# A change to a kernel

A Trainium2 kernel in raw Bass. Each change is traced through the code before it is run; then its result is given, and at the end why.

## The inputs

From the reference program:

~~~python
D_MODEL = 2048
BATCH = 1
SEQ = 256
DEPTH = 1
MEM_LEN = 256
MIX_W = D_MODEL
LRU_W = MIX_W // 4
LRU_BLOCKS = 4
LRU_CONV = 4
LRU_C = 8.0
ML_W = 3 * MIX_W // 8
ML_HEADS = 4
ML_DH = ML_W // ML_HEADS
ML_QKV_BLOCK = 4
ML_CONV = 4
ML_CHUNK = 128
MO_W = MIX_W - LRU_W - ML_W
MO_HEADS = 6
MO_DH = MO_W // MO_HEADS
MOBA_BLOCK = 256
MOBA_TOPK = 3
MOBA_Q_CHUNK = 16
XA_HEADS = 4
XA_DH = 128
XA_W = XA_HEADS * XA_DH
RMS_EPS = 1e-6
LN_EPS = 1e-5
NEG_INF = -1e30
SPLIT_SIZES = (LRU_W, LRU_W, ML_W, ML_W, ML_W, ML_HEADS, ML_HEADS, MO_W, MO_W, MO_W, MO_W)
IN_COLS = sum(SPLIT_SIZES)
SPLIT_POINTS = tuple(int(v) for v in np.cumsum(SPLIT_SIZES)[:-1])
DEPTH_2 = 2
GRID_W = 64
CTX_LEN = 256
N_MIXERS = 2
N_POOL_LAYERS = (DEPTH_2 + N_MIXERS - 1) // N_MIXERS
N_MLA_LAYERS = DEPTH_2 // N_MIXERS
POOL_WIDTH = D_MODEL
POOL_GROUPS = 4
POOL_GROUP_DIM = POOL_WIDTH // POOL_GROUPS
POOL_WINDOWS = (2, 4, 8, 16)
MLA_HEADS = 16
Q_LORA_RANK = 512
KV_LORA_RANK = 512
Q_BLOCK = 128
def setup_inputs(seed=0):
    out = dict(first_inputs(seed))
    for name, value in second_inputs(seed + 1).items():
        if name != "x":
            out[name + "_2"] = value
    return out
def setup_inputs(seed=0):
    import zlib
    import numpy as np
    out = dict(_drawn_inputs(seed))
    spreads = {}
    factors = {'mix_norm_g': 2.87,
     'lru_ba': 8.0,
     'lru_bx': 8.0,
     'ml_conv_b': 5.031,
     'ml_bi': 64.0,
     'ml_norm_g': 7.864,
     'xa_norm_g': 8.0,
     'mem_norm_g': 8.0,
     'ada_b_2': 3.274,
     'pool_b_grp_2': 8.0,
     'mla_q_norm_2': 3.429}
    for name, (base, spread) in spreads.items():
        noise = np.random.default_rng([zlib.crc32(name.encode()), seed]).standard_normal(out[name].shape)
        drawn = base * np.exp(spread * noise) if base else spread * noise
        out[name] = jnp.asarray(drawn.astype(out[name].dtype))
    for name, factor in factors.items():
        out[name] = (out[name] * factor).astype(out[name].dtype)
    return out
~~~

## The kernel

This version passes the check below. Parts that the changes do not touch are left out, as marked.

~~~python
from contextlib import ExitStack
import numpy as np
import concourse.bass as bass
from concourse import mybir
F32 = mybir.dt.float32
F32R = mybir.dt.float32r
ACT = mybir.ActivationFunctionType
ALU = mybir.AluOpType
AX = mybir.AxisListType
P = 128
T = 256
D = 2048
KD = D // P
GW = 512
KC = 4
# ... lines 16 to 18 left out
class Product:
    def __init__(self, name, w, chunks, groups, tiles, seqs, kind, k_groups=1, stride=GW, width=None, pack=None,
                 half=0, src="xs", dest=None, col0=0, korder=None, banks=8, first=None):
        self.name, self.w = name, w
        self.chunks = chunks
        self.groups = groups
        self.tiles = tiles
        self.seqs = seqs
        self.kind = kind
        self.stride = stride
        self.width = width or tiles * P
        self.pack = pack
        self.half = half
        self.src = src
        self.dest = dest
        self.col0 = col0
        self.korder = korder or list(range(chunks))
        self.banks = banks
        self.first = first
        self.primed = 0
        self.two_sums = kind == "sum1"
RINGS = {8: [0, 1, 2, 3, 5, 6, 7], 5: [0, 1, 2, 3, 7], 6: [0, 1, 2, 3, 6, 7], 4: [0, 1, 2, 3]}
def plan(steps):
    chunk = tile = turn = 0
    banks = 8
    count = {"dve": 0, "act": 0}
    last = {}
    for p in steps:
        p.chunk0, p.tile0 = chunk, tile
        p.freed = "act" if p.kind in ("copy1", "copy2", "grp", "gain1", "gain2") else "dve"
        p.free0 = count[p.freed]
# ... lines 50 to 52 left out
        if p.banks != banks:
            turn, banks = 0, p.banks
        if p.first is not None:
            turn = p.first
        for i in range(p.groups):
            for n in range(p.tiles):
                if p.banks == 2:
                    bank = 2 * (i % 2) + n // 2
                    count[p.freed] += 1
                    p.bank[i, n], p.bank_wait[i, n] = bank, None if n % 2 else last.get(bank)
# ... lines 63 to 68 left out
                p.bank[i, n], p.bank_wait[i, n] = bank, last.get(bank)
                last[bank] = (p.freed, count[p.freed])
    return chunk
VECTORS = [
# ... lines 73 to 87 left out
    of = {
        "mem_g": a["mem_norm_g"][0], "mix_g": a["mix_norm_g"][0], "c": a["c_2"][0], "c_ctx": a["c_ctx_2"],
        "lru_conv_w": a["lru_conv_w"][0], "xa_g": a["xa_norm_g"][0], "final_g": a["final_norm_g"],
        "pre0": a["pre_norm_2"][0], "ada_b0": a["ada_b_2"][0], "ada_b1": a["ada_b_2"][1], "pre1": a["pre_norm_2"][1],
        "post0": a["post_norm_2"][0], "post1": a["post_norm_2"][1], "pool_b": a["pool_b_grp_2"][0],
        "pool_s": a["pool_scale_2"][0], "ml_conv_w": a["ml_conv_w"][0], "ml_conv_b": a["ml_conv_b"][0],
# ... lines 94 to 103 left out
LX, LZ, U, O, Z, G = 40, 44, 48, 54, 60, 66
XAK, XAV = 32, 36
CT0 = 16
YT0 = 32
KT, KTOK = 67, 73
MIXED = [16 + n for n in range(16)] + [67, 68, 69, 70, 48, 49, 50, 51]
# ... lines 110 to 112 left out
class Steps:
    def __init__(self, sem, order):
        self.sem, self.order, self.done = sem, {key: n + 1 for n, key in enumerate(order)}, 0
        self.chain = None
    def inc(self, ins, *key):
        self.done += 1
        assert self.order[key] == self.done, (key, self.order[key], self.done)
        ins.then_inc(self.sem, 1)
        if self.chain:
            self.chain.wait_ge(self.sem, self.done)
    def wait(self, eng, *key):
        eng.wait_ge(self.sem, self.order[key])
def build(nc, a, out):
    w_in, w_out = a["w_in"][0], a["w_out"][0]
    wq, wkv, wo = a["xa_wq"][0], a["xa_wkv"][0], a["xa_wo"][0]
# ... lines 128 to 136 stand in the diff
    xo = Product("xo", wo, 1, 4, 4, 1, "add1", src="ps", dest=0, banks=6)
    pu = [Product(f"pu{g}", pw_in, 4, 1, 4, 2, "copy2", dest=("pool_u", g), col0=g * GW, banks=6) for g in range(4)]
    pg = [Product(f"pg{g}", a["pool_w_grp_2"][0][g], 1, 1, 4, 2, "grp", src="ps", dest=("y", 4 * g), banks=6) for g in range(4)]
    pgate = [Product(f"pgate{g}", pw_in, 4, 1, 4, 2, "gate2", dest=("y", 4 * g), col0=D + g * GW, banks=6) for g in range(4)]
    po = Product("po", pw_out, 4, 4, 4, 2, "gain2", src="mixed", dest=("y", 0), korder=[3, 2, 1, 0], banks=6)
    ckv = Product("ckv", mw_in, 4, 1, 4, 2, "copy2", dest=("y", 4), col0=GW, banks=6)
    kr = Product("kr", mw_in, 4, 1, 1, 2, "copy2", dest=("kr", 0), col0=2 * GW, width=64, pack="twice", banks=6)
# ... lines 144 to 150 left out
    uq = [Product(f"uq{j}", mw_uq, 1, 1, 3, 1, "copy1", half=1, width=384, pack="heads", col0=384 * j, dest=Q_SETS[j % 2], banks=4)
          for j in range(8)]
    ukv = [Product(f"ukv{j}", mw_ukv, 1, 1, 4, 2, "copy2", src="ps", col0=GW * j, dest=KV_SETS[j % 2], banks=4) for j in range(8)]
    mo = Product("mo", mw_out, 4, 4, 2, 1, "token", width=GW, banks=4)
    pool_chain = [pu[3], pu[2], pg[3], pu[1], pg[2], pu[0], pg[1], pgate[3], pg[0], pgate[2], pgate[1], pgate[0], po]
    products = [kv, win_a, win_b, win_c, mixa, mixo, xq, xo] + pool_chain + [cq, mg01, mg2, ckv, kr, mg3]
    for j in range(8):
# ... lines 158 to 168 stand in the diff
    STRIP0, STRIP1, FIRST_ROWS = 28, 76, 64
    SPARSE[po] = {(i, j): 2 if (i, j) < (3, 2) else 0 for i in range(4) for j in range(4)}
    UNITS, unit = {}, 0
    for p in products:
        for key in [(p.name, i, j) for i in range(p.groups) for j in range(p.chunks)]:
            n = SPARSE[p].get(key[1:], 0) if p in SPARSE else ada.get(p, 0)
            UNITS[key] = list(range(unit, unit + n))
# ... lines 176 to 179 left out
    ctx = ExitStack()
    with ctx:
        def sb(name, shape, dt=F32):
            return ctx.enter_context(nc.sbuf_tensor(name, shape, dt))
        def sem(name):
            return ctx.enter_context(nc.semaphore(name))
        all_steps = []
        def steps(name, order):
            st = Steps(sem(name), order)
            all_steps.append((name, st))
            return st
        BIG = sb("big", [P, NB, T])
# ... lines 192 to 204 left out
        PV = sb("vectors", [P, 3 * P])
        place = vector_places()
        V = {name: PV[:, place[name]:place[name] + n] for name, n in VECTORS}
        MODS = sb("modulations", [P, 6, KD])
        SC = sb("silu_c", [P, 2, KD])
        ident = sb("ident", [P, P])
        ones = sb("ones", [P, P])
        RST = sb("rstd", [P, T])
        small = sb("small", [P, 64])
        CQ_BIAS = sb("latent_query_bias", [P, 4])
        EPS = small[:, 60:61]
        EPSLN = small[:, 61:62]
        EPSSQ = small[:, 62:63]
        PB = [ctx.enter_context(nc.psum_tensor(f"bank{i}", [P, 512], F32)) for i in range(8)]
        raw_ready = [[sem(f"raw_ready{n}{h}") for h in range(2)] for n in range(2)]
        hi_ready, lo_ready, chunk_done, tile_done = sem("hi_ready"), sem("lo_ready"), sem("chunk_done"), sem("tile_done")
        dve_freed, act_freed = sem("bank_freed_dve"), sem("bank_freed_act")
        gate_ready, resid = sem("gate_ready"), sem("residual_step")
        ada_loaded = [sem("ada_loaded0"), sem("ada_loaded1")]
        ada_summed, rows_moved, rows_turned = sem("ada_summed"), sem("ada_rows_moved"), sem("ada_rows_turned")
        gate_rows_in = sem("gate_rows_in")
        ada_link = sem("ada_link")
        strips_done, strip_columns = sem("ada_strips_done"), sem("strip_columns")
# ... lines 228 to 234 stand in the diff
        def spare(n):
            return XSF[:, n // 2, n % 2, T:2 * T]
        SMALL = PSF[:, :, :, :].rearrange("p k a t -> p (k a t)")
        blockmask, mlmask = spare(19)[:, 0:P], spare(19)[:, P:2 * P]
        block = ctx.enter_context(nc.Block())
        def sp_chunk(sp, p, i, j):
            c = p.chunk0 + p.chunks * i + j
            slot = c % 2
            cols = slice(p.col0 + p.stride * i, p.col0 + p.stride * i + p.width)
            for h in range(2):
                if c >= 2:
                    sp.wait_ge(lo_ready, 2 * (c - 2) + h + 1)
                row = (p.korder[j] * KC + 2 * h) * P
                src = p.w[row:row + 2 * P, cols].rearrange("(k p) n -> p k n", p=P)
                sp.dma_start(RAW[:, slot, 2 * h:2 * h + 2, 0:p.width], src).then_inc(raw_ready[slot][h], 16)
# ... lines 250 to 256 left out
        def sp_unit(sp, u):
            part, us = u % 8, u % 2
            if u >= 2 and in_strips(u - 2):
                sp.wait_ge(strips_done, (u - 2 - STRIP0) // 2 + 1)
            elif u >= 2:
                sp.wait_ge(ada_link, links(u - 1))
            layer, m = divmod(u // 8, 12)
            src = a["ada_w_2"][layer, 2 * part * P:2 * (part + 1) * P, GW * m:GW * (m + 1)]
            sp.dma_start(ARAW[:, us], src.rearrange("(k p) n -> p k n", p=P)).then_inc(ada_loaded[us], 16)
# ... lines 266 to 279 left out
        def act_high(act, p, i, j):
            c = p.chunk0 + p.chunks * i + j
            slot = c % 2
            for h in range(2):
                act.wait_ge(raw_ready[slot][h], 16 * (c // 2 + 1))
                if c >= 2:
                    act.wait_ge(chunk_done, 2 * (c - 2) + h + 1)
                ks = slice(2 * h, 2 * h + 2)
                for view in packed(p):
                    ins = nc.scalar.activation(view(HI[:, slot, ks, :], False), view(RAW[:, slot, ks, :], True), ACT.Copy)
                ins.then_inc(hi_ready, 1)
        def dve_low(dve, p, i, j):
            c = p.chunk0 + p.chunks * i + j
            slot = c % 2
            for h in range(2):
                dve.wait_ge(hi_ready, 2 * c + h + 1)
                ks = slice(2 * h, 2 * h + 2)
                for view in packed(p):
                    ins = nc.vector.tensor_sub(view(LO[:, slot, ks, :], False), view(RAW[:, slot, ks, :], True),
                                               view(HI[:, slot, ks, :], False).bitcast(F32))
                ins.then_inc(lo_ready, 1)
# ... lines 301 to 305 left out
        def dest_ap(p, i, n):
# ... lines 307 to 310 left out
            if isinstance(p.dest, tuple):
                where, t0 = p.dest
# ... lines 313 to 325 left out
        def act_evac(act, p, i, only=None):
            for n in range(p.tiles) if only is None else [only]:
                if p.kind == "copy1":
                    wait_tile(act, p, i, n)
                    nc.scalar.activation(dest_ap(p, i, n), PB[p.bank[i, n]][:, 0:T], ACT.Copy).then_inc(act_freed, 1)
                elif p.kind == "copy2":
# ... lines 332 to 334 left out
                    if p.dest[0] == "pool_u":
                        if p.dest[1] < 3:
                            act.wait_ge(split_lo, splits[f"pp{p.dest[1] + 1}"] + n + 1)
                        src = src.rearrange("p (s t) -> p s t", s=2)
                        d = d[:, :, 8:8 + T]
                    nc.scalar.activation(d, src, ACT.Copy).then_inc(act_freed, 1)
                elif p.kind == "grp":
# ... lines 342 to 345 left out
                    nc.scalar.activation(dest_ap(p, i, n), PB[p.bank[i, n]][:, :], ACT.Identity,
                                         bias=PBS[:, k:k + 1], scale=V["pool_s"][:, k:k + 1]).then_inc(act_freed, 1)
                elif p.kind == "gain2":
# ... lines 349 to 352 left out
                    for q in range(2):
                        nc.scalar.activation(d[:, q * T:(q + 1) * T], bank[:, q * T:(q + 1) * T], ACT.Copy,
                                             scale=MODS[:, 4 + q, k:k + 1])
                    if k >= 3:
                        po_dve.wait(act, "s", k - 2)
                    nc.scalar.activation(ACC2 if k == 0 else SQ2[k % 2], bank[:, :], ACT.Square).then_inc(act_freed, 1)
# ... lines 359 to 368 left out
        def dve_evac(dve, p, i, only=None):
            for n in range(p.tiles) if only is None else [only]:
                d = dest_ap(p, i, n)
                if p.kind == "sum1":
                    wait_tile(dve, p, i, n)
                    both = PB[p.bank[i, n]][:, :].rearrange("p (s t) -> p t s", s=2)
                    nc.vector.tensor_reduce(d, both, AX.X, ALU.add).then_inc(dve_freed, 1)
                if p.kind == "gate1":
                    dve.wait_ge(gate_ready, p.gate0 + p.tiles * i + n + 1)
                    nc.vector.tensor_tensor(d, d, PB[p.bank[i, n]][:, 0:T], ALU.mult).then_inc(dve_freed, 1)
                elif p.kind == "add1":
                    wait_tile(dve, p, i, n | 1 if p.banks == 2 else n)
                    nc.vector.tensor_tensor(d, own_half(p, PB[p.bank[i, n]], n), d, ALU.add).then_inc(dve_freed, 1)
                elif p.kind == "root1":
                    wait_tile(dve, p, i, n)
                    nc.vector.tensor_tensor(d, PB[p.bank[i, n]][:, 0:T], RM if p is kv else RST[:, :], ALU.mult).then_inc(dve_freed, 1)
                elif p.kind == "latent1":
                    wait_tile(dve, p, i, n)
                    bank = PB[p.bank[i, n]]
                    nc.vector.tensor_copy(CQ_BIAS[:, n:n + 1], bank[:, T:T + 1])
                    nc.vector.tensor_tensor(d, bank[:, 0:T], RX, ALU.mult).then_inc(dve_freed, 1)
                elif p.kind == "gate2":
                    dve.wait_ge(gate_ready, p.gate0 + n + 1)
                    nc.vector.tensor_tensor(GT(p, n), GT(p, n), PB[p.bank[i, n]][:, :], ALU.mult).then_inc(dve_freed, 1)
                    dve.wait_ge(dve_freed, p.free0 + n + 1)
                    nc.vector.tensor_tensor(d, GT(p, n), d, ALU.mult).then_inc(resid, 1)
        def dve_unit(dve, u):
# ... lines 396 to 402 left out
            for k in range(2):
                for v in range(sides):
                    if (part == 0 or u == STRIP1) and k == 0:
                        ins = nc.vector.tensor_scalar(ACC[:, v], ARAW[:, us, k], SC[:, v, 2 * part:2 * part + 1], None, ALU.mult)
                    else:
                        dve.wait_ge(ada_link, links(u) + sides * k + v + 1 - sides)
                        ins = nc.vector.scalar_tensor_tensor(ACC[:, v], ARAW[:, us, k],
                                                             SC[:, v, 2 * part + k:2 * part + k + 1], ACC[:, v],
                                                             ALU.mult, ALU.add)
                    ins.then_inc(ada_link, 1)
        def dve_ada(dve, p, i, j):
            for u in UNITS[p.name, i, j]:
                if not in_strips(u):
                    dve_unit(dve, u)
# ... lines 417 to 422 stand in the diff
                nc.vector.tensor_copy(ZC[:, :, 11 + 12 * v:12 + 12 * v], SC[:, v, :].unsqueeze(2)).then_inc(strip_columns, 1)
            nc.vector.tensor_tensor(SUM4[:, :], ident[:, 0:24], ident[:, 32:56], ALU.add).then_inc(strip_columns, 1)
            for n in range(2):
                dve.wait_ge(strip_columns, 4 + n)
                nc.vector.tensor_tensor(SUM4[:, :], SUM4[:, :], ident[:, 64 + 32 * n:88 + 32 * n], ALU.add).then_inc(strip_columns, 1)
# ... lines 428 to 460 left out
        def act_rows(act, turn):
# ... lines 462 to 465 left out
            nc.scalar.activation(ROWS[turn][0:rows_, :], PB[4][0:rows_, :], ACT.Copy).then_inc(rows_moved, 1)
# ... lines 467 to 471 left out
        def pool_gate_rows(pool):
            pool.wait_ge(chunk_done, 2 * (mg3.chunk0 + mg3.chunks))
            for q in range(4):
                bias = a["ada_b_2"][1:2, 2 * D + GW * q:2 * D + GW * (q + 1)]
                gain = a["post_norm_2"][1:2, GW * q:GW * (q + 1)]
                pool.dma_start(GATE_BIAS[q], halves(bias).to_broadcast([P, 2, T])).then_inc(gate_rows_in, 16)
                pool.dma_start(GATE_GAIN[q], halves(gain).to_broadcast([P, 2, T])).then_inc(gate_rows_in, 16)
# ... lines 479 to 495 left out
        def pe_block(pe, p, i, j, n, k):
# ... lines 497 to 500 left out
            first, last = j == 0 and k == 0, j == p.chunks - 1 and k == KC - 1
# ... lines 502 to 519 left out
        def pe_chunk(pe, p, i, j, slab=None):
            c = p.chunk0 + p.chunks * i + j
            for h in range(2):
                pe.wait_ge(lo_ready, 2 * c + h + 1)
                for n in range(p.tiles):
                    if j == 0 and h == 0:
                        pe_bank(pe, p, i, n)
                    for k in (2 * h, 2 * h + 1):
                        ins = pe_block(pe, p, i, j, n, k)
                    if n == p.tiles - 1:
                        ins.then_inc(chunk_done, 1)
                    elif h == 1 and j == p.chunks - 1:
                        ins.then_inc(tile_done, 1)
            if slab is not None:
                pe_modulation(pe, slab)
# ... lines 535 to 576 left out
        def slab_after(p, i, j):
            done = [u for u in UNITS[p.name, i, j] if (u % 2 == 0 if in_strips(u) else u % 8 == 7 or u == STRIP0 - 1)]
            return done[0] if done else None
# ... lines 580 to 600 left out
        def act_product(act, p, former=None, last=True):
            for i in range(p.groups):
                for j in range(p.chunks):
                    if unprimed(p, i, j):
                        act_high(act, p, i, j)
                    if j == 0 and i:
                        act_evac(act, p, i - 1)
                    elif j == 0 and former:
                        act_evac(act, former, former.groups - 1)
            if last:
                act_evac(act, p, p.groups - 1)
        def dve_product(dve, p, former=None):
            for i in range(p.groups):
                for j in range(p.chunks):
                    if unprimed(p, i, j):
                        dve_low(dve, p, i, j)
                    if former and i == 0 and j == 0:
                        dve_evac(dve, former, former.groups - 1)
                    if p is win_a and i and j == 0:
                        dve_evac(dve, win_a, i - 1)
                    dve_ada(dve, p, i, j)
        def pe_product(pe, p, ready=None):
            for i in range(p.groups):
                for j in range(p.chunks):
                    if i == 0 and ready:
                        ready(pe, j)
# ... lines 627 to 636 stand in the diff
            act.wait_ge(loaded[h], 16)
            return nc.scalar.activation(rows[:, h], rows[:, h], ACT.Square, accum_out=sums[:, h:h + 1])
        def row_diagonal(diag, sums, h):
            return nc.vector.tensor_scalar(diag[:, h * P:(h + 1) * P], ident[:, :], sums[:, h:h + 1], None, ALU.mult)
        def src_tiles(n, k, count=1):
            t0, st = n["src"]
# ... lines 643 to 647 left out
        def act_norm_high(act, n, first=0, last=None):
            for k in range(first, n["nk"] if last is None else last):
                act.wait_ge(hf_ready, n["hf0"] + k + 1)
                if n["shift"] is None:
                    nc.scalar.activation(n["dst"](k, 0), hf_tile(n, k), ACT.Copy).then_inc(xh_ready, 1)
                else:
                    nc.scalar.activation(n["dst"](k, 0), hf_tile(n, k), ACT.Identity, bias=n["shift"](k)).then_inc(xh_ready, 1)
        def dve_operand(dve, n, first, last):
            def low(k):
                dve.wait_ge(xh_ready, n["xh0"] + k + 1)
                hf, hi, lo = hf_tile(n, k), n["dst"](k, 0).bitcast(F32), n["dst"](k, 1)
                if n["shift"] is None:
                    nc.vector.tensor_sub(lo, hf, hi).then_inc(xs_ready, 1)
                else:
                    nc.vector.scalar_tensor_tensor(lo, hf, n["shift"](k), hi, ALU.add, ALU.subtract).then_inc(xs_ready, 1)
# ... lines 663 to 665 left out
                nc.vector.scalar_tensor_tensor(hf_tile(n, k), src_tiles(n, k), n["gain"](k), n["rst"],
                                               ALU.mult, ALU.mult).then_inc(hf_ready, 1)
# ... lines 668 to 694 left out
        sc_act = sem("silu_c_sigmoid")
        def dve_setup(dve):
            setup.inc(nc.vector.memset(ones[:, :], 1.0), "ones")
            setup.inc(nc.vector.memset(EPS, RMS_EPS), "eps")
            setup.inc(nc.vector.memset(EPSLN, LN_EPS), "epsln")
            setup.inc(nc.vector.memset(EPSSQ, RMS_EPS * RMS_EPS), "epssq")
            setup.inc(nc.vector.memset(PICK[:, :], 0.0), "pick0")
            setup.wait(dve, "pick0")
            setup.inc(nc.vector.memset(PICK[:, 31:32], 1.0), "pick1")
# ... lines 704 to 716 stand in the diff
            setup.wait(pe, "ones")
            for i in range(2):
                for j in range(4):
                    if i == 0:
                        front_dve.wait(pe, "lm", j)
                    pe_chunk(pe, kv, i, j, slab_after(kv, i, j))
                    if (i, j) == (0, 2):
                        front_dve.wait(pe, "am", 3)
# ... lines 725 to 734 stand in the diff
            act.dma_start(PV[:, :], a["vectors"]).then_inc(vec_in, 16)
            act.dma_start(ident[:, :], a["ident"]).then_inc(ident_in, 16)
            act.wait_ge(vec_in, 16)
            for v, name in enumerate(("c", "c_ctx")):
# ... lines 739 to 795 stand in the diff
                act.dma_start(spare(16 + n)[0:4, :], a["sel"][:, n * T:(n + 1) * T]).then_inc(sel_in, 16)
            act.dma_start(blockmask, a["blockmask"]).then_inc(blocks_in, 16)
            act.dma_start(mlmask, a["mlmask"]).then_inc(mask_in, 16)
            for n, w in enumerate(("ml_wq", "ml_wk", "ml_wv")):
                act.dma_start(MW[:, n], a[w][0].rearrange("(t g) i o -> (g i) t o", g=32)).then_inc(mw_in, 16)
            act_product(act, win_b, last=False)
# ... lines 802 to 824 stand in the diff
            dve_low(dve, kv, 0, 1)
# ... lines 826 to 835 stand in the diff
            assert place["c"] == CCOL and place["c_ctx"] == CCOL + 16
            setup.wait(dve, "silu")
            dve_low(dve, kv, 0, 2)
# ... lines 839 to 868 stand in the diff
            dve_evac(dve, win_b, 0)
# ... lines 870 to 878 stand in the diff
            sp_chunk(sp, kv, 0, 1)
# ... lines 880 to 896 stand in the diff
        stages = {"pe": 0, "act": 0, "dve": 0}
        def stage_end(eng, me):
            stages[me] += 1
            eng.drain().then_inc(ends[me], 1)
# ... lines 901 to 905 left out
        def dve_log1p(dve, st, y, t, z, z2, out_):
# ... lines 907 to 916 left out
            last = "h17"
            for c in (15, 13, 11, 9, 7, 5, 3):
                st.wait(dve, last)
                last = f"h{c}"
                st.inc(v.scalar_tensor_tensor(t, t, 1.0 / c, z2, ALU.add, ALU.mult), last)
            st.wait(dve, last)
# ... lines 923 to 926 left out
        mw_in = sem("ml_w_in")
# ... lines 928 to 931 left out
        gb_in = sem("gate_bias_in")
# ... lines 933 to 952 left out
        def act_lru_tap(act, b):
            lru_tap.inc(nc.scalar.activation(xc(b), tile(LX + b), ACT.Identity, bias=V["lru_conv_b"][:, b:b + 1],
                                             scale=V["lru_conv_w"][:, 12 + b:13 + b]), "c3", b)
# ... lines 956 to 961 left out
            lru_dve.inc(v.scalar_tensor_tensor(sp4, spz, 2.0, spt, ALU.mult, ALU.add), "sp")
# ... lines 963 to 1009 left out
        split_hi, split_lo = sem("split_high"), sem("split_low")
# ... lines 1011 to 1016 left out
        def act_split(act, name, k, src, dst):
            nc.scalar.activation(dst, src, ACT.Copy).then_inc(split_hi, 1)
# ... lines 1019 to 1032 left out
        fg_in, sel_in, lw_in = sem("forget_rows_in"), sem("sel_in"), sem("lru_w_in")
# ... lines 1034 to 1038 left out
        def act_rates(act):
            s = nc.scalar.activation
            mg_dve.wait(act, "bm")
            mg_act.inc(s(rows(25).rearrange("p (c l) -> p c l", c=2), rB.rearrange("p (c l) -> p c l", c=2), ACT.Exp,
                         scale=-1.0), "em")
# ... lines 1044 to 1132 left out
        def act_ml_tap(act, i):
            ml_tap.inc(nc.scalar.activation(UCT(i), tile(U + i), ACT.Identity, bias=V["ml_conv_b"][:, i:i + 1],
                                            scale=V["ml_conv_w"][:, 18 + i:19 + i]), "c3", i)
# ... lines 1136 to 1186 left out
        units = [(h, c) for h in range(4) for c in range(2)]
# ... lines 1188 to 1477 left out
        def pe_middle(pe):
# ... lines 1479 to 1483 left out
            for c in range(8):
                i, j = divmod(c, 2)
                pe_chunk(pe, mixa, i, j, slab_after(mixa, i, j))
                pe_moba(pe, c)
        def act_middle(act):
            for c in range(24):
                i, j = divmod(c, 4)
                if c == 0:
# ... lines 1492 to 1504 stand in the diff
        def dve_middle(dve):
            for c in range(24):
                i, j = divmod(c, 4)
                if c == 0:
# ... lines 1509 to 1519 stand in the diff
            dve_moba(dve, 8)
            dve_evac(dve, mixa, 3)
        def slopes(n):
# ... lines 1523 to 1526 left out
        dist_in = sem("distances_in")
# ... lines 1528 to 1537 left out
        exp_table = sem("exp_table")
# ... lines 1539 to 1556 left out
        def pe_cross(pe):
# ... lines 1558 to 1574 left out
            for h in range(HEADS):
                pe.wait_ge(dve_freed, xq.free0 + h + 1)
# ... lines 1577 to 1586 left out
        def act_cross(act):
# ... lines 1588 to 1601 left out
            def high(h):
                cr_pe.wait(act, "o", h)
                act_split(act, "xo", h, cr_out(h)[:, 0:T], cr_operand(h, 0))
            s(small[:, 63:64], EPS, ACT.Exp).then_inc(exp_table, 1)
# ... lines 1606 to 1618 left out
        def dve_cross(dve):
# ... lines 1620 to 1631 left out
            def low(h):
                dve_split(dve, "xo", h, cr_out(h)[:, 0:T], cr_operand(h, 1), cr_operand(h, 0))
# ... lines 1634 to 1660 left out
        def pe_moba(pe, c):
# ... lines 1662 to 1686 left out
            def output(h):
# ... lines 1688 to 1690 left out
                else:
                    mb_act.wait(pe, "v", 2)
                for kt in range(2):
                    ins = pe.matmul(PB[7][:, 0:T], tile(MV[h])[:, kt * P:(kt + 1) * P], MP(h)[:, kt, :],
# ... lines 1695 to 1701 stand in the diff
                scores(0)
            elif c == 1:
                turn_values(2)
                scores(1)
# ... lines 1706 to 1715 left out
        def act_moba(act, c):
# ... lines 1717 to 1721 left out
            def exponentials(h):
# ... lines 1723 to 1725 left out
                for qt in range(2):
                    mb_act.inc(s(ML(h)[:, qt, :], ML(h)[:, qt, :], ACT.Exp, bias=mb_stat(h)[:, qt:qt + 1], scale=scale_o,
                                 accum_out=mb_stat(h)[:, 2 + qt:3 + qt]), "e", h, qt)
            def probs(h):
                mb_pe.wait(act, "t", h)
                if h >= 2:
# ... lines 1732 to 1737 stand in the diff
                values(0)
                values(1)
                exponentials(0)
            elif c == 2:
# ... lines 1742 to 1798 left out
        def dve_mods(dve, l, turn):
# ... lines 1800 to 1802 left out
            for w in range(2):
                v.tensor_tensor(four_cols(MODS[:, 2 + w, :]), turned(turn)[:, w, 0:4, :], four_cols(V[f"ada_b{l}"][:, 0:16]), ALU.add).then_inc(md, 1)
                v.tensor_tensor(four_cols(MODS[:, w, :]), turned(turn)[:, w, 4:8, :], four_cols(V[f"ada_b{l}"][:, 16:32]), ALU.add).then_inc(md, 1)
                mdc[0] += 2
                dve.wait_ge(md, mdc[0])
                v.scalar_tensor_tensor(MODS[:, w, :], MODS[:, w, :], 1.0, V[f"pre{l}"], ALU.add, ALU.mult).then_inc(md, 1)
                mdc[0] += 1
        GFS = MODS[:, 4, :]
        def dve_final_gains(dve):
            v = nc.vector
            dve.wait_ge(md, mdc[0])
            v.tensor_tensor(MODS[:, 0, :], MODS[:, 0, :], V["final_g"], ALU.mult).then_inc(md, 1)
            v.tensor_tensor(GFS, V["final_g"], V["final_g"], ALU.mult).then_inc(md, 1)
            mdc[0] += 2
        def dve_gates(dve, l, turn):
# ... lines 1818 to 1820 left out
            for w in range(2):
                v.tensor_tensor(four_cols(MODS[:, 4 + w, :]), turned(turn)[:, w, 8:12, :], four_cols(V[f"ada_b{l}"][:, 32:48]), ALU.add).then_inc(md, 1)
                mdc[0] += 1
                dve.wait_ge(md, mdc[0])
                v.tensor_tensor(MODS[:, 4 + w, :], MODS[:, 4 + w, :], V[f"post{l}"], ALU.mult).then_inc(md, 1)
# ... lines 1826 to 1859 left out
        def act_mixo(act):
            s = nc.scalar.activation
            def operand(i):
                for n in range(4):
                    k = 4 * i + n
                    act.wait_ge(dve_freed, mixo.free0 + k + 1)
# ... lines 1866 to 1872 left out
            for q in range(4):
                act.dma_start(four_of(CT0, q), a["ctx_t"][:, 4 * q:4 * q + 4, :]).then_inc(ctx_in[q], 16)
# ... lines 1875 to 1902 left out
        def dve_mixo(dve):
# ... lines 1904 to 1942 left out
            ctx_dve.wait(dve, "rx")
# ... lines 1944 to 1970 left out
        def act_xo(act):
            def squares(i):
                for n in range(4):
                    k = 4 * i + n
                    act.wait_ge(dve_freed, xo.free0 + k + 1)
                    if n == 0 and i:
                        xo_pe.wait(act, "s", i - 1)
                    xo_act.inc(nc.scalar.activation(SQM[n], tile(k), ACT.Square, scale=GFS[:, k:k + 1]), "s", k)
# ... lines 1979 to 2017 left out
        PBS = small[:, 0:16]
        edges_in = sem("edge_factors_in")
        def GT(p, n):
            t0 = 32 if p is pgate[3] else 64
# ... lines 2022 to 2030 left out
        def dve_pool(dve, g, n):
# ... lines 2032 to 2049 left out
            last = "el"
            if g:
# ... lines 2052 to 2054 left out
                last = "er"
# ... lines 2056 to 2071 left out
        def act_gated(act, q):
            last = pg[0] if q == 3 else pgate[0]
# ... lines 2074 to 2080 left out
        def act_pools(act):
            former = None
            for p in pool_chain[:-1]:
# ... lines 2084 to 2109 left out
                former = p
# ... lines 2111 to 2123 left out
        def dve_pools(dve):
            former = None
            for p in pool_chain[:-1]:
# ... lines 2127 to 2172 left out
                former = p
# ... lines 2174 to 2282 left out
                po_dve.inc(nc.vector.tensor_tensor(ACC2[:, 0:T], ACC2[:, 0:T], tile(72 + n), ALU.add), "sx", n)
# ... lines 2284 to 2314 left out
        four = lambda r: r.unsqueeze(1).to_broadcast([P, 4, T])
# ... lines 2316 to 2409 left out
        def dve_latents(dve):
# ... lines 2411 to 2429 left out
            def squares(q):
                post_act.wait(dve, "c", q)
                st.inc(v.tensor_tensor(SQC[0], SQC[0], SQC[q], ALU.add), "ca", q)
# ... lines 2433 to 2582 left out
        before = lambda j, u, n: divmod(4 * j + u - n, 4)
# ... lines 2584 to 3022 left out
~~~

## The check

Each version is built for the chip and then run in the instruction-level simulator with its race detector on. The run must end, and the outputs must be finite and agree with the reference within bounds. A version can fail by a data race, a semaphore race, a deadlock, NaN or inf, wrong values, a read of memory that it has not written, or a refusal by the build. The simulator fills memory that was never written with NaN and refuses most reads of bytes that still belong to an earlier tile. The race detector takes semaphore waits and drains, with what follows from them, as order. Queue order serves between TensorE's matmuls and transposes, except in the row-tile case below; on another engine it does not order a compute instruction's write after an earlier compute instruction's read, whatever the distance. It also counts as data races, when nothing orders them, two engines on one PSUM bank and 32-partition quadrant, reads included; two matmuls from different row tiles of one tiling mode into one bank and quadrant; and two Pool instructions in which different Q7 cores both read or both write the same 16 partitions, the cores being counted from each operand's start partition. A wait on an engine's compute instruction covers its earlier compute instructions. Most reads of SBUF or PSUM bytes last written under another tensor's name are refused, padding included.

## Change 1, to the kernel above

~~~diff
--- before.py
+++ after.py
@@ -128,9 +128,9 @@
     pw_in, pw_out = a["pool_w_in_2"][0], a["pool_w_out_2"][0]
     mw_in, mw_out, mw_uq, mw_ukv = a["mla_w_in_2"][0], a["mla_w_out_2"][0], a["mla_w_uq_2"][0], a["mla_w_ukv_2"][0]
     kv = Product("kv", wkv, 4, 2, 4, 1, "root1", half=1, dest=XAK, banks=5)
-    win_a = Product("win_a", w_in, 4, 6, 4, 1, "sum1", dest=LX)
-    win_b = Product("win_b", w_in, 4, 1, 3, 1, "sum1", dest=LX + 24, col0=6 * GW)
-    win_c = Product("win_c", w_in, 4, 6, 4, 1, "copy1", dest=MIXED, col0=3336, banks=4)
+    win_a = Product("win_a", w_in, 4, 6, 4, 1, "root1", dest=LX)
+    win_b = Product("win_b", w_in, 4, 1, 3, 1, "root1", dest=LX + 24, col0=6 * GW)
+    win_c = Product("win_c", w_in, 4, 6, 4, 1, "root1", dest=MIXED, col0=3336, banks=4)
     mixa = Product("mixa", w_out, 2, 4, 4, 1, "add1", half=1, dest=0, korder=[0, 1], banks=2)
     mixo = Product("mixo", w_out, 2, 4, 4, 1, "add1", half=1, dest=0, korder=[2, 3], banks=2)
     xq = Product("xq", wq, 4, 1, 4, 1, "root1", dest=40, banks=5)
@@ -158,11 +158,10 @@
         products += [uq[j], ukv[j]]
     products += [mo]
     plan(products)
-    ada = {win_a: 1, po: 2}
+    ada = {win_a: 1, win_b: 1, po: 2}
     ada.update({p: 1 for p in pu})
     ada.update({p: 2 for p in pg + pgate + uq + ukv})
-    SPARSE = {kv: {(1, 0): 2, (1, 1): 2},
-              win_c: {divmod(c, 4): 2 for c in range(1, 24, 2)},
+    SPARSE = {win_c: {divmod(c, 4): 2 for c in range(1, 24, 2)},
               mixa: {(i, 1): 2 for i in range(4)},
               mixo: {(i, 1): 2 for i in range(4)},
               xq: {(0, 1): 2, (0, 3): 2}, xo: {(1, 0): 2, (3, 0): 2}}
@@ -228,7 +227,7 @@
         freed = {"dve": dve_freed, "act": act_freed}
         ident_in, blocks_in, mask_in, vec_in = [sem(n + "_in") for n in ("ident", "blockmask", "mlmask", "vectors")]
         mem_in, x_in, ctx_in = [[sem(f"{n}_in{q}") for q in range(4)] for n in ("mem", "x", "ctx")]
-        x_rows_in, ctx_rows_in = [[sem(f"{n}_rows_in{h}") for h in range(2)] for n in ("x", "ctx")]
+        ctx_rows_in = [sem(f"ctx_rows_in{h}") for h in range(2)]
         hf_ready, xh_ready, xs_ready = sem("normed"), sem("operand_high"), sem("operand_ready")
         out_done, md = sem("out_done"), sem("modulation_step")
         tile = lambda t: BIG[:, t, :]
@@ -417,6 +416,7 @@
         ZC = ACC[:, :, :].rearrange("p a t -> p (a t)")[:, 0:16 * 43].rearrange("p (k c) -> p k c", c=43)
         def dve_strip_columns(dve):
             dve.wait_ge(ada_summed, sums_before(STRIP0 // 8 + 1))
+            dve.wait_ge(ident_in, 16)
             nc.vector.memset(ZC, 0.0).then_inc(strip_columns, 1)
             dve.wait_ge(strip_columns, 1)
             for v in range(2):
@@ -627,10 +627,10 @@
                     pe_chunk(pe, p, i, j, slab_after(p, i, j))
         def tok(t0):
             return BIG[:, t0:t0 + 16, :].rearrange("p (a k) t -> p a (k t)", a=2)
-        X_ROWS, CTX_ROWS = tok(48), tok(48)
+        CTX_ROWS = tok(48)
         RM = tile(76)
-        DIAG_X, DIAG_CTX = tile(77), tile(48)
-        XSUM, CTXSUM = small[:, 18:20], small[:, 58:60]
+        DIAG_CTX = tile(48)
+        CTXSUM = small[:, 58:60]
         def load_rows(eng, rows, src, h, loaded):
             eng.dma_start(rows[:, h], src[h * P:(h + 1) * P, :]).then_inc(loaded[h], 16)
         def row_squares(act, rows, h, sums, loaded):
@@ -704,13 +704,10 @@
         front_pe = steps("front_pe", [("rm",), ("rx",)])
         root_table = sem("root_table")
         front_act = steps("front_act_steps", [("hm", 0), ("hm", 1), ("sm", 0), ("hm", 2), ("sm", 1), ("hm", 3), ("sm", 2),
-                          ("sm", 3), ("rm",), ("sx", 0), ("sx", 1), ("rx",), ("gx", 0), ("gx", 1), ("hx", 0), ("hx", 1),
-                          ("gx", 2), ("gx", 3), ("hx", 2), ("hx", 3)])
+                          ("sm", 3), ("rm",)] + [("hx", q) for q in range(4)] + [("sx", q) for q in range(4)] + [("rx",)])
         front_dve = steps("front_dve_steps", [("lm", 0), ("lm", 1), ("lm", 2), ("lm", 3), ("am", 1), ("am", 2), ("am", 3),
-                          ("rm",), ("rx",), ("dx", 0), ("dx", 1), ("bx",), ("nx", 0), ("nx", 1),
-                          ("lx", 0), ("lx", 1), ("nx", 2), ("lx", 2), ("nx", 3), ("lx", 3)])
+                          ("rm",)] + [("lx", q) for q in range(4)] + [("ax", q) for q in range(1, 4)] + [("rx",)])
         SQF = [BIG[:, 64:68, :], BIG[:, 68:72, :], BIG[:, 40:44, :], BIG[:, 44:48, :]]
-        HFX = [BIG[:, 72:76, :], BIG[:, 68:72, :]]
         four_of = lambda t0, q: BIG[:, t0 + 4 * q:t0 + 4 * q + 4, :]
         operand_of = lambda half, q, part: XS[:, 4 * q:4 * q + 4, part, half * T:(half + 1) * T]
         def pe_front(pe):
@@ -725,10 +722,18 @@
                         for k in range(4):
                             ins = pe.matmul(PB[5][:, 0:T], ones[:, :], SQF[0][:, k, :], start=k == 0, stop=k == 3)
                         front_pe.inc(ins, "rm")
+            for i in range(6):
+                for j in range(4):
+                    if i == 0:
+                        front_dve.wait(pe, "lx", j)
                     if (i, j) == (1, 0):
-                        front_dve.wait(pe, "dx", 1)
-                        front_pe.inc(pe.matmul(PB[6][:, 0:T], ones[:, :], DIAG_X, start=True, stop=True), "rx")
-            pe_product(pe, win_a, lambda e, j: front_dve.wait(e, "lx", j))
+                        front_act.wait(pe, "rx")
+                    pe_chunk(pe, win_a, i, j, slab_after(win_a, i, j))
+                    if (i, j) == (0, 2):
+                        front_dve.wait(pe, "ax", 3)
+                        for k in range(4):
+                            ins = pe.matmul(PB[6][:, 0:T], ones[:, :], SQF[0][:, k, :], start=k == 0, stop=k == 3)
+                        front_pe.inc(ins, "rx")
             pe_product(pe, win_b)
         def act_front(act):
             s = nc.scalar.activation
@@ -739,57 +744,43 @@
                 s(SC[:, v, :], V[name], ACT.Sigmoid).then_inc(sc_act, 1)
             setup.wait(act, "eps")
             s(small[:, 63:64], EPS, ACT.Sqrt).then_inc(root_table, 1)
-            def memory_high(q):
-                act.wait_ge(mem_in[q], 16)
+            def channels_high(half, t0, gain, q, loaded, name):
+                act.wait_ge(loaded[q], 16)
                 for k in range(4):
-                    ins = s(operand_of(1, q, 0)[:, k, :], tile(CT0 + 4 * q + k), ACT.Copy,
-                            scale=V["mem_g"][:, 4 * q + k:4 * q + k + 1])
-                front_act.inc(ins, "hm", q)
-            def memory_squares(q):
-                front_act.inc(s(SQF[q], four_of(CT0, q), ACT.Square), "sm", q)
+                    ins = s(operand_of(half, q, 0)[:, k, :], tile(t0 + 4 * q + k), ACT.Copy,
+                            scale=V[gain][:, 4 * q + k:4 * q + k + 1])
+                front_act.inc(ins, name, q)
+            def squares(t0, q, name):
+                front_act.inc(s(SQF[q], four_of(t0, q), ACT.Square), name, q)
+            memory_high = lambda q: channels_high(1, CT0, "mem_g", q, mem_in, "hm")
+            x_high = lambda q: channels_high(0, 0, "mix_g", q, x_in, "hx")
             memory_high(0)
             act_high(act, kv, 0, 0)
             memory_high(1)
             act_high(act, kv, 0, 1)
-            memory_squares(0)
+            squares(CT0, 0, "sm")
             memory_high(2)
-            memory_squares(1)
+            squares(CT0, 1, "sm")
             memory_high(3)
-            memory_squares(2)
-            memory_squares(3)
+            squares(CT0, 2, "sm")
+            squares(CT0, 3, "sm")
             act_high(act, kv, 0, 2)
             act_high(act, kv, 0, 3)
             front_pe.wait(act, "rm")
             front_act.inc(s(RM, PB[5][:, 0:T], ACT.Sqrt, bias=EPS, scale=1.0 / D), "rm")
-            for h in range(2):
-                front_act.inc(row_squares(act, X_ROWS, h, XSUM, x_rows_in), "sx", h)
-            front_act.wait(act, "sx", 1)
-            front_act.inc(s(XSUM, XSUM, ACT.Sqrt, bias=EPS, scale=1.0 / D), "rx")
-            def gained(q):
-                act.wait_ge(x_in[q], 16)
-                if q == 1:
-                    front_dve.wait(act, "am", 3)
-                if q >= 2:
-                    front_dve.wait(act, "lx", q - 2)
-                for k in range(4):
-                    ins = s(HFX[q % 2][:, k, :], tile(4 * q + k), ACT.Copy, scale=V["mix_g"][:, 4 * q + k:4 * q + k + 1])
-                front_act.inc(ins, "gx", q)
-            def high(q):
-                front_dve.wait(act, "nx", q)
-                front_act.inc(s(operand_of(0, q, 0), HFX[q % 2], ACT.Copy), "hx", q)
-            gained(0)
-            gained(1)
-            act_high(act, kv, 1, 0)
-            high(0)
-            high(1)
-            act_high(act, kv, 1, 1)
-            gained(2)
-            gained(3)
-            act_high(act, kv, 1, 2)
-            high(2)
-            high(3)
-            act_high(act, kv, 1, 3)
-            act_product(act, win_a, last=False)
+            for j in range(4):
+                act_high(act, kv, 1, j)
+                x_high(j)
+            for j in range(4):
+                act_high(act, win_a, 0, j)
+                if j == 0:
+                    for q in range(4):
+                        squares(0, q, "sx")
+            front_pe.wait(act, "rx")
+            front_act.inc(s(RST[:, :], PB[6][:, 0:T], ACT.Sqrt, bias=EPS, scale=1.0 / D), "rx")
+            for i in range(1, 6):
+                for j in range(4):
+                    act_high(act, win_a, i, j)
             act.dma_start(LW[:, 0:4], a["lru_wa"][0].rearrange("g i o -> i g o")).then_inc(lw_in, 16)
             act.dma_start(LW[:, 4:8], a["lru_wx"][0].rearrange("g i o -> i g o")).then_inc(lw_in, 16)
             for n in range(2):
@@ -802,23 +793,22 @@
             act_high(act, win_c, 0, 0)
         def dve_front(dve):
             v, st = nc.vector, front_dve
-            four = RST[:, :].unsqueeze(1).to_broadcast([P, 4, T])
             dve_setup(dve)
             dve.wait_ge(vec_in, 16)
-            def memory_low(q):
-                front_act.wait(dve, "hm", q)
+            def channels_low(half, t0, gain, q, high, name):
+                front_act.wait(dve, high, q)
                 for k in range(4):
-                    ins = v.scalar_tensor_tensor(operand_of(1, q, 1)[:, k, :], tile(CT0 + 4 * q + k),
-                                                 V["mem_g"][:, 4 * q + k:4 * q + k + 1],
-                                                 operand_of(1, q, 0)[:, k, :].bitcast(F32), ALU.mult, ALU.subtract)
-                st.inc(ins, "lm", q)
-            def normed(q):
-                front_act.wait(dve, "gx", q)
-                st.wait(dve, "bx")
-                st.inc(v.tensor_tensor(HFX[q % 2], HFX[q % 2], four, ALU.mult), "nx", q)
-            def low(q):
-                front_act.wait(dve, "hx", q)
-                st.inc(v.tensor_sub(operand_of(0, q, 1), HFX[q % 2], operand_of(0, q, 0).bitcast(F32)), "lx", q)
+                    ins = v.scalar_tensor_tensor(operand_of(half, q, 1)[:, k, :], tile(t0 + 4 * q + k),
+                                                 V[gain][:, 4 * q + k:4 * q + k + 1],
+                                                 operand_of(half, q, 0)[:, k, :].bitcast(F32), ALU.mult, ALU.subtract)
+                st.inc(ins, name, q)
+            def add_squares(squared, name, q):
+                front_act.wait(dve, squared, q)
+                if q > 1:
+                    st.wait(dve, name, q - 1)
+                st.inc(v.tensor_tensor(SQF[0], SQF[0], SQF[q], ALU.add), name, q)
+            memory_low = lambda q: channels_low(1, CT0, "mem_g", q, "hm", "lm")
+            x_low = lambda q: channels_low(0, 0, "mix_g", q, "hx", "lx")
             memory_low(0)
             dve_low(dve, kv, 0, 0)
             memory_low(1)
@@ -826,10 +816,7 @@
             memory_low(2)
             memory_low(3)
             for q in range(1, 4):
-                front_act.wait(dve, "sm", q)
-                if q > 1:
-                    st.wait(dve, "am", q - 1)
-                st.inc(v.tensor_tensor(SQF[0], SQF[0], SQF[q], ALU.add), "am", q)
+                add_squares("sm", "am", q)
             dve.wait_ge(sc_act, 2)
             setup.inc(v.tensor_tensor(SC[:, :, :], SC[:, :, :], PV[:, CCOL:CCOL + 32].rearrange("p (v k) -> p v k", v=2),
                                       ALU.mult), "silu")
@@ -839,30 +826,31 @@
             dve_low(dve, kv, 0, 3)
             front_act.wait(dve, "rm")
             st.inc(v.reciprocal(RM, RM), "rm")
+            st.wait(dve, "rm")
+            for j in range(4):
+                dve_low(dve, kv, 1, j)
+                if j == 0:
+                    dve_evac(dve, kv, 0)
+                x_low(j)
+            for j in range(4):
+                dve_low(dve, win_a, 0, j)
+                if j == 0:
+                    dve_evac(dve, kv, 1)
+                elif j == 1:
+                    add_squares("sx", "ax", 1)
+                    add_squares("sx", "ax", 2)
+                elif j == 2:
+                    add_squares("sx", "ax", 3)
+                dve_ada(dve, win_a, 0, j)
             front_act.wait(dve, "rx")
-            st.inc(v.reciprocal(XSUM, XSUM), "rx")
+            st.inc(v.reciprocal(RST[:, :], RST[:, :]), "rx")
             st.wait(dve, "rx")
-            dve.wait_ge(ident_in, 16)
-            for h in range(2):
-                st.inc(row_diagonal(DIAG_X, XSUM, h), "dx", h)
-            dve_low(dve, kv, 1, 0)
-            dve_evac(dve, kv, 0)
-            front_pe.wait(dve, "rx")
-            st.inc(v.tensor_copy(RST[:, :], PB[6][:, 0:T]), "bx")
-            normed(0)
-            normed(1)
-            low(0)
-            dve_ada(dve, kv, 1, 0)
-            dve_low(dve, kv, 1, 1)
-            low(1)
-            dve_ada(dve, kv, 1, 1)
-            dve_low(dve, kv, 1, 2)
-            normed(2)
-            low(2)
-            normed(3)
-            low(3)
-            dve_low(dve, kv, 1, 3)
-            dve_product(dve, win_a, former=kv)
+            for i in range(1, 6):
+                for j in range(4):
+                    dve_low(dve, win_a, i, j)
+                    if j == 0:
+                        dve_evac(dve, win_a, i - 1)
+                    dve_ada(dve, win_a, i, j)
             dve_product(dve, win_b, former=win_a)
             dve_strip_columns(dve)
             dve_low(dve, win_c, 0, 0)
@@ -870,9 +858,6 @@
         def sp_front(sp):
             def load(t0, src, q, loaded):
                 sp.dma_start(four_of(t0, q), src[:, 4 * q:4 * q + 4, :]).then_inc(loaded[q], 16)
-            def units(i, j):
-                for u in UNITS[kv.name, i, j]:
-                    sp_unit(sp, u)
             load(CT0, a["mem_t"], 0, mem_in)
             sp_chunk(sp, kv, 0, 0)
             load(CT0, a["mem_t"], 1, mem_in)
@@ -880,17 +865,10 @@
             load(CT0, a["mem_t"], 2, mem_in)
             load(CT0, a["mem_t"], 3, mem_in)
             sp_chunk(sp, kv, 0, 2)
-            load_rows(sp, X_ROWS, a["x"][0], 0, x_rows_in)
             sp_chunk(sp, kv, 0, 3)
-            load_rows(sp, X_ROWS, a["x"][0], 1, x_rows_in)
-            load(0, a["x_t"], 0, x_in)
-            sp_chunk(sp, kv, 1, 0)
-            units(1, 0)
-            for q in range(1, 4):
+            for q in range(4):
                 load(0, a["x_t"], q, x_in)
-            for j in range(1, 4):
-                sp_chunk(sp, kv, 1, j)
-                units(1, j)
+                sp_chunk(sp, kv, 1, q)
             sp_product(sp, win_a)
             sp_product(sp, win_b)
         ends = {"pe": sem("stage_end_pe"), "act": sem("stage_end_act"), "dve": sem("stage_end_dve")}
@@ -1492,13 +1470,9 @@
                     act_high(act, win_c, 0, 1)
                 elif c not in (1, 2, 19):
                     act_high(act, win_c, i, j)
-                if j == 0 and i:
-                    act_evac(act, win_c, i - 1)
                 act_beside(act, c)
             for c in range(8):
                 act_high(act, mixa, *divmod(c, 2))
-                if c == 0:
-                    act_evac(act, win_c, 5)
                 act_moba(act, c)
             act_high(act, mixo, 0, 0)
             act_moba(act, 8)
@@ -1509,11 +1483,15 @@
                     dve_low(dve, win_c, 0, 1)
                 elif c not in (1, 19):
                     dve_low(dve, win_c, i, j)
+                if j == 0 and i:
+                    dve_evac(dve, win_c, i - 1)
                 dve_beside(dve, c)
                 dve_ada(dve, win_c, i, j)
             for c in range(8):
                 i, j = divmod(c, 2)
                 dve_low(dve, mixa, i, j)
+                if c == 0:
+                    dve_evac(dve, win_c, 5)
                 dve_moba(dve, c)
                 dve_ada(dve, mixa, i, j)
             dve_low(dve, mixo, 0, 0)
@@ -1695,7 +1673,7 @@
                                     start=kt == 0, stop=kt == 1)
                 mb_pe.inc(ins, "o", h)
             if c == 0:
-                pe.wait_ge(act_freed, win_c.free0 + 24)
+                pe.wait_ge(dve_freed, win_c.free0 + 24)
                 mf_dve.wait(pe, "y", 5)
                 turn_values(0)
                 turn_values(1)
@@ -1732,6 +1710,7 @@
                     mb_pe.wait(act, "o", h - 2)
                 mb_act.inc(s(MP(h).rearrange("p a t -> p (a t)"), PB[6][:, :], ACT.Copy), "pt", h)
             if c == 0:
+                act.wait_ge(dve_freed, win_c.free0 + 24)
                 for h in range(6):
                     mb_z.inc(s(tile(O + h), tile(MZ[h]), ACT.Sigmoid), "z", h)
             elif c == 1:
~~~

### Trace

1. The diff in order.
- `win_a`, `win_b`: `sum1` to `root1`. `win_c`: `copy1` to `root1`, so its banks are now freed by DVE through `dve_freed`.
- `ada`/`SPARSE`: kv loses its 4 units and win_b gains 4.
- `x_rows_in` goes.
- `dve_strip_columns` gains an `ident_in` wait.
- `X_ROWS`, `DIAG_X`, `XSUM`, `HFX` go.
- The step orders of `front_act` and `front_dve` are rewritten.
- `pe_front`: win_a is written out, and a ones matmul goes into bank 6.
- `act_front`: `x_high` writes XS half 0, squares go into SQF, a root goes into RST.
- `dve_front`: `x_low`, `ax` sums, reciprocal of RST, then evacuations with RST.
- `sp_front`: loads of x alternate with kv chunks.
- Middle: win_c is evacuated on DVE, and two waits move to `dve_freed`.

2. Arithmetic. The old operand was x·gain·rstd. The new one is x·gain, split into high and low, and `root1` multiplies by `RST[:, :]`. The rstd depends on the token, which is the free index of `PB[...][:, 0:T]`, so scaling after the sum is the same product. RST = 1/sqrt(sum/D + eps): the matmul by `ones` of SQF[0], summed over k = 0..3 after q = 1..3 are added, covers all 16 channel tiles. The squares are of `four_of(0, q)`, raw x without gain, as they should be. The G tile of win_b is linear too, with biases added later. Does `root1` work with half 0? xq is such a product.

3. Unit numbering. win_a has 6·4 = 24 chunks of one unit, giving 0..23; win_b gives 24..27. The old count was 4 + 24 = 28 = `STRIP0`. win_c still starts at 28. Slabs end at units 7, 15, 23 and 27; the last is win_b (0,3). `dve_product(dve, win_b, ...)` and `pe_product(pe, win_b)` both emit the units and the slab, and `dve_strip_columns` follows win_b, waiting for four sums. `sp_product` is left out; it takes win_b as it took win_a.

4. Step orders. ACT: after "rm", each kv chunk j is followed by hx j, giving hx 0..3; after win_a (0,0) come sx 0..3, then rx. This matches the new list. DVE: rm, lx 0..3, ax 1, 2 at j=1, ax 3 at j=2, rx. This matches. PE: rm, rx. The assertion in `inc` holds.

5. Can the front deadlock? SP: x q=0 goes before kv (1,0), whose chunk c=4 waits only for `lo_ready` of c=2. ACT: `act_high(kv,1,0)` waits for chunk 2 on PE, then x_high(0). DVE: low(1,0), evacuation of kv 0, x_low(0). PE runs kv (1,0) after its lo and needs bank 0, freed by the evacuation of kv 0, which waits for PE chunk (0,3) only. The cycle is open.

6. win_a group 0: PE needs lx j and the banks kv last used. DVE frees the last of them at `dve_evac(dve, kv, 1)` right after low(0,0). DVE at j=2 issues ax 3; PE waits for ax 3 after (0,2) and runs the bank 6 matmul. ACT has issued highs 0..3 before waiting for front_pe "rx"; the high of (0,3) needs chunk (0,1) only. DVE has issued low(0,3) and unit 3 before waiting for front_act "rx". PE waits for front_act "rx" only at (1,0). All are satisfied in turn.

7. Is bank 6 safe? kv's ring is 0,1,2,3,7. win_a restarts the 8 ring: group 0 on 0..3, group 1 on 5,6,7,0 if the omitted lines advance turn by one. ACT reads bank 5 for rm and bank 6 for rx; `front_act.wait(pe, "rx")` at (1,0) precedes writes to either and covers the earlier rm read. No conflict in banks 5 or 6.

8. SQF reuse. `squares(0, 0, "sx")` overwrites tiles 64..67, read by PE for rm; ACT passed `front_pe.wait(act, "rm")`, which itself follows am 3, so DVE's reads of SQF 1..3 are finished too. SQF[2], SQF[3] are tiles 40..47, the destinations of win_a groups 0 and 1. DVE read them in ax 2 and ax 3, and writes them only after `st.wait(dve, "rx")`, whose completion covers both. win_b writes 64..66, read by PE's rx matmul; DVE waited for front_act rx, which waited for front_pe rx. This closes.

9. RM is tile 76, produced by ACT, inverted by DVE, with a new `st.wait(dve, "rm")` before the evacuations of kv. Nothing in the front writes 72..76 now apart from RM. XS half 0 is written while PE reads half 1 for kv: disjoint columns. x tiles 0..15 are read by ACT squares and later written by mixa on DVE; rx orders that.

10. `ident`: the old DVE wait in the front is gone with the diagonals. The next printed DVE reader is `SUM4` from `ident[:, 0:24]`, after the new wait. PE work after that follows `lo_ready` of win_c chunks issued behind it, so it inherits the order. Slab sums appear to use `PICK`; those lines are left out.

11. Last evacuations. win_a 0..4 are evacuated in the loop at i=1..5, and 5 by `former=win_a`. ACT's `act_product(act, win_b, last=False)` with no former evacuates nothing for win_b's one group.

12. Middle. At c=4: DVE low (1,0), evacuation of group 0, `dve_beside(4)`. PE's chunk (1,0) needs bank 0 from that evacuation, which needs only chunk (0,3). At c=20 the same holds with group 4. Group 5 comes after low of mixa (0,0). ACT issues that high before `act_moba(0)`, so its new wait for `win_c.free0 + 24` closes. free0 is now the DVE count 8+24+3 = 35, so the value is 59, the last win_c evacuation. PE's wait at moba 0 takes the same value.

13. Readers of win_c outputs. ACT reads `tile(MZ[h])` only after its new wait; PE waits before `turn_values`. DVE's reads follow its own writes. Reads in the omitted parts of `act_beside` cannot be checked.

14. Destinations of win_c: 16..31 held memory tiles in the front, read long before; what the left-out lines keep there later is not checked. Tiles 67..70 and 48..51 overlap KT and U. ACT reads U in `act_ml_tap`, and the conv consumes "c3"; other readers of KT are left out. The write moved from ACT to DVE at the same point of the schedule, so a reader on ACT once covered by ACT's own waits could be open. No printed line shows one. RST must also stay intact until mixa; the printed lines show no writer in the middle.

15. Weighing: every wait in the front closes, counts match, banks are guarded. The riskiest new access is the evacuation of win_a group 0 into tiles 40..43 over SQF[2], closed by `st.wait(dve, "rx")`. What stays open are overwrites by DVE of destinations of win_c, such as tiles 67..70 and 48..51, against readers in omitted code; a fault there would be a data race. The forecast is a pass.

Verdict before the run: it passes the check (chance of passing: 74 in 100).

### Result

The version passed the check. It also gave the right result on a Trainium2 chip.

## Why change 1 passed

A near version failed with a data race:

~~~text
RaceCondition: Single-core race (core 0)
READ(ident) without proper synchronization with prior op WRITE(ident) that updates ident_in to 16, but this READ only waited on ident_in >= 0. The prior op is SDMA packets on HWDGE queue of Activation (qActDynamicHW) engines 0,1,2,3,4,5,6,7,8,9,10,11,12,13,14,15 (#1 on engine 0).
Prior Instruction I-1257 : ACT DMACopy out=[dt.float32@ident_set:[[128, 128], [1, 128]]] in=[dt.float32@in_ident_set:[[128, 128], [1, 128]]] queue=qActDynamicHW mode=Copy oob_is_err=True cce_op=AluOpType.bypass single_packet=False ant_dge_precooked=True  update:S[ident_in]+=16
[cut]
~~~

From that version to this one:

~~~diff
--- before.py
+++ after.py
@@ -417,4 +417,5 @@
         def dve_strip_columns(dve):
             dve.wait_ge(ada_summed, sums_before(STRIP0 // 8 + 1))
+            dve.wait_ge(ident_in, 16)
             nc.vector.memset(ZC, 0.0).then_inc(strip_columns, 1)
             dve.wait_ge(strip_columns, 1)
~~~

The most exposed place is the first read of `ident` on the vector engine. Before the change, `dve_front` held `dve.wait_ge(ident_in, 16)` ahead of `row_diagonal(DIAG_X, XSUM, h)`. That wait also covered every later `ident` read on that engine. The change removes the diagonals and that wait with them, yet `dve_strip_columns` still reads `ident[:, 0:24]` and `ident[:, 32:56]` for `SUM4`.

The line that keeps this right is the new `dve.wait_ge(ident_in, 16)` in `dve_strip_columns`. The near version differs only by lacking it. Its message says `READ(ident)` "only waited on ident_in >= 0", against the DMA `I-1257`, `act.dma_start(ident[:, :], a["ident"])`. The reading instruction is cut off; it is likely the first `SUM4` add.

The rule comes from the message and the stated check: a read of DMA-written bytes must be ordered after the DMA by a wait or a drain, or by what follows from them; here the wait for the full completion increment of 16 gives that order. The Trainium skill's DMA page says that only the full 16 means the data has landed. Long elapsed time does not count as order.

The rest holds because the token's rstd factors out of the sum over channels. Also, `st.wait(dve, "rx")` precedes every win_a evacuation over SQF tiles, and for `win_c.free0 + 24` the PE wait moved from `act_freed` to `dve_freed`, while ACT gained a new wait on `dve_freed`. How the near version would behave on a chip is not run.

The trace in hindsight. The forecast was right. Step 10 decided it: it saw that the old `ident` wait went with the diagonals and that the new one precedes `SUM4`. The last step nevertheless ranked the SQF[2] overwrite as riskiest. One item of step 1 is false: it says two waits move to `dve_freed`, but only PE's wait moves and ACT's wait is new, as step 12 says. Recounted: 24 + 4 = 28 units = `STRIP0`; 8 + 24 + 3 = 35, and 35 + 24 = 59.

Step 3 (`sums_before`), step 7 (how turn advances), step 10 (slab sums and `PICK`) and step 14 (readers of tiles 16..31, 67..70 and 48..51) rested on left-out lines. Step 13's "DVE's reads follow its own writes" gives issue order, not a closing wait; those reads are not printed. The pass settles these doubts under the check's rules.

To carry over. When a change removes a block that held an engine's wait on a DMA-loaded constant, find that engine's next read of the constant and check that a wait for the full 16 still stands before it.
